# A change to a kernel

A Trainium2 kernel in Tile. Each change is traced through the code before it is run; then its result is given, and at the end why.

## The inputs

From the reference program:

~~~python
D_MODEL = 1024
BATCH = 1
SEQ = 256
DEPTH = 1
LRU_WIDTH = 512
LRU_BLOCKS = 8
LRU_BD = LRU_WIDTH // LRU_BLOCKS
LRU_C = 8.0
CONV_W = 4
DIFF_HEADS = 4
DIFF_HD = 64
DIFF_QBLK = 128
SWA_HEADS = 8
SWA_KV_HEADS = 2
SWA_GROUP = SWA_HEADS // SWA_KV_HEADS
SWA_HD = 64
WINDOW = 128
SWA_BLK = WINDOW
N_BRANCHES = 3
BRANCH_WIDTH = 512
REL_BUCKETS = 32
REL_MAX_DIST = 128
N_ATTN_HEADS = DIFF_HEADS + SWA_HEADS
N_EXPERTS = 32
TOP_K = 4
D_FF = 1024
SWIGLU_LIMIT = 7.0
SWIGLU_ALPHA = 1.702
MOE_BLK = 128
NORM_EPS = 1e-6
NEG_INF = -1e30
IN_SPLITS = (LRU_WIDTH, LRU_WIDTH,
             DIFF_HEADS * 2 * DIFF_HD, DIFF_HEADS * 2 * DIFF_HD, DIFF_HEADS * 2 * DIFF_HD,
             SWA_HEADS * SWA_HD, SWA_KV_HEADS * SWA_HD, SWA_KV_HEADS * SWA_HD,
             N_BRANCHES * D_MODEL)
IN_WIDTH = sum(IN_SPLITS)
MEM_LEN = 256
SSM_WIDTH = 512
SSM_GROUP = 16
SSM_GROUPS = SSM_WIDTH // SSM_GROUP
SSM_STATE = 64
DSA_HEADS = 8
DSA_HEAD_DIM = 64
IDX_HEADS = 4
IDX_DIM = 64
def setup_inputs(seed=0):
    out = dict(first_inputs(seed))
    for name, value in second_inputs(seed + 1).items():
        if name != "x":
            out[name + "_2"] = value
    return out
def setup_inputs(seed=0):
    import zlib
    import numpy as np
    out = dict(_drawn_inputs(seed))
    spreads = {}
    factors = {'norm_mix': 3.009,
     'lru_ba': 8.0,
     'lru_bx': 8.0,
     'diff_qnorm': 3.5,
     'diff_knorm': 8.0,
     'diff_subln': 3.221,
     'swa_qnorm': 6.079,
     'swa_knorm': 4.982,
     'swa_sinks': 5.72,
     'b1': 4.225,
     'b2': 5.015,
     'g_mem_2': 8.0,
     'lam_re_2': 200.0,
     'c_re_2': 175.616,
     'g_q_2': 30.292,
     'g_k_2': 28.281,
     'g_qm_2': 8.0,
     'g_km_2': 8.0,
     'b_expert_2': 34.092,
     'lam_im_2': 64.0,
     'log_dt_2': 64.0,
     'b_re_2': 64.0,
     'b_im_2': 64.0,
     'c_im_2': 64.0,
     'w_glu_2': 4.536,
     'g_ffn_2': 6.79,
     'b_group_2': 8.0}
    for name, (base, spread) in spreads.items():
        noise = np.random.default_rng([zlib.crc32(name.encode()), seed]).standard_normal(out[name].shape)
        drawn = base * np.exp(spread * noise) if base else spread * noise
        out[name] = jnp.asarray(drawn.astype(out[name].dtype))
    for name, factor in factors.items():
        out[name] = (out[name] * factor).astype(out[name].dtype)
    return out
~~~

## The kernel

This version passes the check below. Parts that the changes do not touch are left out, as marked.

~~~python
import math
from contextlib import ExitStack
import numpy as np
import concourse.bass as bass
import concourse.tile as tile
from concourse import mybir
from concourse._compat import with_exitstack
F32 = mybir.dt.float32
F32R = mybir.dt.float32r
BF = mybir.dt.bfloat16
I32 = mybir.dt.int32
AF = mybir.ActivationFunctionType
OP = mybir.AluOpType
AX = mybir.AxisListType
ET = mybir.EngineType
PSUM = bass.MemoryType.PSUM
# ... lines 17 to 21 left out
RMAGIC = 12582912.0
# ... lines 23 to 30 left out
def shape_constants():
    i = np.arange(128)
    inv = (1.0 / (np.float32(10000.0) ** (np.arange(0, 64, 2, dtype=np.float32) / np.float32(64)))).astype(np.float32)
    sel4 = np.zeros((128, 4))
    for j in range(4):
        sel4[32 * j, j] = 1
    parts = {
        "ident": np.eye(128), "anti": np.eye(128)[::-1], "strict": i[:, None] < i[None, :],
        "iota256": np.broadcast_to(np.arange(256), (128, 256)), "inv": np.broadcast_to(inv, (128, 32)), "sel4": sel4,
        "stack32": i[:, None] % 32 == np.arange(32)[None, :],
    }
    u = np.arange(383)
    d = 255 - u
    dd = np.clip(d, 0, 255)
    ratio = np.log(np.maximum(dd, 1).astype(np.float32) / np.float32(16)) / np.float32(math.log(128 / 16))
    large = 16 + (ratio * np.float32(16)).astype(np.int32)
    bucket = np.where(dd < 16, dd, np.minimum(large, 31))
    hot = np.zeros((33, 2, 383))
    for w, ok in enumerate((d >= 0, (d >= 0) & (d < 128))):
        hot[bucket[ok], w, u[ok]] = 1
        hot[32, w, ~ok] = 1
    return {k: np.asarray(v, np.float32) for k, v in parts.items()}, hot.reshape(33, 766).astype(np.float32)
def as_columns(v):
    return np.ascontiguousarray(np.asarray(v).reshape(-1, 128).T)
def twice(v):
    return np.tile(np.asarray(v).reshape(-1, 1), (2, 1))
def on_all(v):
    v = np.asarray(v).reshape(1, -1)
    return np.broadcast_to(v, (128, v.shape[1]))
def lay_out(g):
    consts, hot = shape_constants()
    first = {"c": as_columns(g["c"]), "norm_mix": as_columns(g["norm_mix"]), "b_ada": as_columns(g["b_ada"]),
             **{n: v for n, v in consts.items() if n != "anti"}}
    def blocks(w):
        m = np.zeros((128, 4, 128), np.float32)
# ... lines 66 to 68 left out
        return m.reshape(128, 512)
    second = {n: as_columns(g[n]) for n in ("norm_ffn", "conv_b", "conv_w", "lru_ba", "lru_bx", "lru_lambda", "diff_subln")}
# ... lines 71 to 78 left out
    e = np.arange(32)
# ... lines 80 to 83 left out
        for i, s0, m in group:
            places[i] = s0 + m
    for i, n in enumerate(places):
        rank[i] = next(order[n])
    route["key_row"], route["rank"], route["places"] = on_all(np.float32(key)), on_all(np.float32(rank)), on_all(np.float32(places))
# ... lines 89 to 95 stand in the diff
    ssm["g_km_2"] = as_columns(g["g_km_2"])
    ssm["g_q_2"] = on_all(g["g_q_2"])
    ssm["g_k_2"] = on_all(g["g_k_2"])
    route2 = {"g_ffn_2": as_columns(g["g_ffn_2"])}
    route2["b_route"] = np.concatenate([on_all(g["b_group_2"]), on_all(g["b_expert_2"])], 1)
    route2["w_route"] = np.concatenate([np.asarray(g["w_group_2"][0]), np.asarray(g["w_expert_2"][0])], 1).reshape(8, 128, 36).transpose(1, 0, 2).reshape(128, 288)
    for n in ("b_re_2", "b_im_2", "c_re_2", "c_im_2"):
        w = np.asarray(g[n][0])
        w = (w if n[0] == "b" else w.transpose(0, 2, 1)).reshape(4, 4, 2, 64, 16)
# ... lines 105 to 111 stand in the diff
    arrays = {n: np.concatenate(list(p.values()), 1) for n, p in packs.items()}
    spans = {}
    for n, p in packs.items():
        o = 0
        for k, v in p.items():
# ... lines 117 to 121 left out
def two_block_kernel(ctx: ExitStack, tc: tile.TileContext, A, spans, out, stop=None, dbg=None, only=None):
    nc = tc.nc
    PE, V, S, G = nc.tensor, nc.vector, nc.scalar, nc.gpsimd
# ... lines 125 to 136 left out
    def chunk(parts):
        i = next((i for i, r in enumerate(rings) if r[2] < r[1]), None)
# ... lines 139 to 168 left out
    packs = {}
    def load_pack(pool, name, eng):
        packs[name] = pool.tile(list(A[name].shape), F32, name=name)
# ... lines 172 to 175 left out
    def CW(name):
        pack, o, m = spans[name]
        return packs[pack][:, o:o + m]
    load_pack(const, "first", nc.sync)
    ident = CW("ident")
# ... lines 181 to 188 left out
        for _ in range(3):
# ... lines 190 to 198 left out
        V.tensor_scalar(n, n, RMAGIC, None, op0=OP.subtract)
# ... lines 200 to 211 left out
        V.scalar_tensor_tensor(y, q, 1.0, s, op0=OP.add, op1=OP.mult)
    def split(hi, lo, x, eng=None, scale=1.0, src=None):
        act(hi, x, AF.Copy, scale=scale)
        if isinstance(scale, float) and scale == 1.0:
            (eng or V).tensor_tensor(lo, x, hi.bitcast(F32), OP.subtract)
        else:
            V.scalar_tensor_tensor(lo, x, scale, hi.bitcast(F32), op0=OP.mult, op1=OP.subtract)
    class Weights:
# ... lines 220 to 228 left out
        def more(self, eng=G):
# ... lines 230 to 237 left out
        def product(self, ps, lhs, nk, done):
            hi, lo = lhs
            p = {}
            for h in range(0, nk, 4):
                for t in range(2):
                    for kk in range(4):
                        whi, wlo = self.ready[0 if t else kk]
                        k, tk = h + kk, slice(128 * t, 128 * t + 128)
# ... lines 246 to 256 left out
    class Lanes:
# ... lines 258 to 263 left out
        def quick(self, name, st):
            self.add(-1, name, st)
# ... lines 266 to 305 left out
            p = psp.tile([128, 2, 2, 128], F32, tag="tp", name="tp")
# ... lines 307 to 313 left out
            p = ps.tile([128, 512], F32, tag="tp", name="prow")
# ... lines 315 to 319 left out
    def mixer1(cx):
        ps = cx.enter_context(tc.tile_pool(name="psA", bufs=2, space=PSUM))
# ... lines 322 to 328 left out
        pa = main.enter_context(tc.tile_pool(name="pa1", bufs=1, side="right"))
# ... lines 330 to 349 left out
        with tc.tile_pool(name="t0", bufs=1, side="right") as t0:
# ... lines 351 to 364 left out
                pb = ps.tile([8, 383], F32, tag="tp", name="pb")
# ... lines 366 to 383 left out
            pc = ps.tile([128, 16], F32, tag="tp", name="pc")
# ... lines 385 to 396 left out
        pa = main.enter_context(tc.tile_pool(name="pa2", bufs=1, side="right"))
        sm = main.enter_context(tc.tile_pool(name="smA", bufs=2, side="right"))
# ... lines 399 to 408 left out
        def pair(name, tag):
# ... lines 410 to 412 left out
        lanes = Lanes(6)
# ... lines 414 to 427 left out
                p = ps.tile([128, 256], F32, tag="tp", name="pada")
# ... lines 429 to 434 left out
                p = ps.tile([128, 2], F32, tag="tp", name="pg2")
# ... lines 436 to 496 left out
            p = ps.tile([128, 4, 128], F32, tag="tp", name="tpq")
# ... lines 498 to 501 left out
        def on_tm(name, t, p):
# ... lines 503 to 524 left out
            elif name == "gr":
                q = sm.tile([128, 512], F32, tag="hq", name="hq")
                raw = sm.tile([128, 512], F32, tag="hsq", name="hsq", bufs=1)
# ... lines 528 to 534 left out
        def diff_stream(hp, b):
            yield from lanes.until("dq", "dk", "small")
            W = 128 * (b + 1)
            sc = [ps.tile([128, 2, 256], F32, tag="sc", name="sc") for _ in range(2)]
# ... lines 539 to 558 left out
            pt = ps.tile([128, 2, 2, 128], F32, tag="tp", name="tpa")
# ... lines 560 to 570 left out
            on = sm.tile([128, 256], F32, tag="on", name="on")
# ... lines 572 to 574 left out
            pt = ps.tile([128, 2, 128], F32, tag="tp", name="tpo")
# ... lines 576 to 578 left out
        def swa_stream(gp, b):
            yield from lanes.until("sq", "skv")
            W = 128 * (b + 1)
            sc = [ps.tile([128, 2, 256], F32, tag="sc", name="sc") for _ in range(2)]
# ... lines 583 to 611 left out
                pt = ps.tile([128, 2, 2, 128], F32, tag="tp", name="tpa")
# ... lines 613 to 627 left out
        def lru_stream():
# ... lines 629 to 631 left out
            cw = CW("conv_w")
# ... lines 633 to 641 left out
                p = ps.tile([128, 2, 256], F32, tag="sc", name="sc")
# ... lines 643 to 758 left out
    class Route:
# ... lines 760 to 769 left out
            self.one = pr.tile([128, 128], BF, name="one")
# ... lines 771 to 775 left out
        def turn(self, dc):
            for k2 in range(2 * dc, 2 * dc + 2):
                p = self.ps.tile([128, 2, 2, 128], F32, tag="tp", name="tp")
# ... lines 779 to 784 left out
                self.pl = self.ps.tile([128, 256], F32, tag="sc", name="pl")
# ... lines 786 to 791 left out
        def logits(self, lg, const):
# ... lines 793 to 796 left out
            m, same = (128, CW("stack32")) if n == 32 else (n, ident[0:n, 0:n])
            ls = self.pr.tile([m, 256], F32, name="rls")
            act(ls, self.pl[0:m, :], AF.Copy)
            p = self.ps.tile([128, 2, n], F32, tag="sc", name="pl2")
# ... lines 801 to 818 left out
            p = self.ps.tile([128, 2, 32], F32, tag="tp", name=tag + "pp")
# ... lines 820 to 822 left out
            pn = self.ps.tile([128, 32], F32, tag="tp", name=tag + "pn")
# ... lines 824 to 841 left out
        V.tensor_scalar(start, start, RMAGIC, None, op0=OP.add)
        V.tensor_scalar(start, start, RMAGIC, None, op0=OP.subtract)
        V.tensor_tensor_scan(end, ones.to_broadcast([128, 32]), start, 0.0, op0=OP.mult, op1=OP.add)
# ... lines 845 to 847 left out
    def static_phase(cx, name, hb, tri, wt, pos, items, groups, loads, n_up, w2_rows, up_part, bias, glu, up_shape, t_bufs, ahead, block, between=None, beside=None, finale=None, pos0=None):
# ... lines 849 to 852 left out
        iota = CW("iota256")
        def bank(tag):
            return psm.tile([128, 512], F32, tag=tag, name="p" + tag, bufs=t_bufs if tag == "t" else 1)
# ... lines 856 to 878 left out
        def turn(g, m, x, tag):
# ... lines 880 to 897 left out
        def collect(ys, p0, py, m):
            dw = 8 * m
            for d in range(128 // m):
                o_, i_ = ys[p0:p0 + m, dw * d:dw * d + dw], py[m * d:m * d + m, 0:dw]
# ... lines 902 to 909 left out
        def overflow():
# ... lines 911 to 923 left out
            with tc.For_i(0, count, 1):
# ... lines 925 to 948 left out
                py = bank("t")
# ... lines 950 to 969 left out
        for e in range(32):
# ... lines 971 to 977 left out
            for gi, p0, s0, m in segs[e]:
                if gi != gnow:
                    gnow, rows_ = gi, sum(x[2] for x in groups[gi])
# ... lines 981 to 1017 left out
            py = bank("t")
# ... lines 1019 to 1039 left out
    def setup_experts1():
# ... lines 1041 to 1046 left out
        pr = E1["route"].enter_context(tc.tile_pool(name="pr", bufs=1, side="right"))
# ... lines 1048 to 1052 left out
        E1.update(pm=pm, pr=pr, xT=xT, b1f=b1f, b1p=b1p, b2s=b2s)
# ... lines 1054 to 1079 left out
        p = ps.tile([128, 32], F32, tag="tp", name="pcr")
# ... lines 1081 to 1085 left out
    def finish_route1(ps, route):
# ... lines 1087 to 1100 left out
        pc = ps.tile([32, 1], F32, tag="tp", name="pcnt")
# ... lines 1102 to 1112 left out
        pi = ps.tile([128, 2, 32], F32, tag="tp", name="pids")
# ... lines 1114 to 1123 left out
        nm = pr.tile([128, 2], F32)
# ... lines 1125 to 1134 left out
        for _ in parts:
            pass
        pT = ps.tile([32, 2, 128], F32, tag="tp", name="pwt")
# ... lines 1138 to 1141 left out
        pp = ps.tile([32, 2, 128], F32, tag="tp", name="ppt")
# ... lines 1143 to 1146 left out
        po = ps.tile([128, 2, 2, 32], F32, tag="tp", name="porder")
# ... lines 1148 to 1154 left out
        E1.update(pos0=pos, pos=pos1, items=items, ids=id_int, b1sel=b1sel, e_col=e_col, wt=w1t, wtT=wtT, hb=route.parts, tri=route.tri)
# ... lines 1156 to 1159 left out
    def experts1(cx):
# ... lines 1161 to 1224 left out
        def finale(bank, mt):
# ... lines 1226 to 1228 left out
            for j in range(2):
                p = bank("u")
                for k in range(4):
                    PE.matmul(p[:, 128 * k:128 * k + 128], mc[:, 40 + 4 * j + k:41 + 4 * j + k].to_broadcast([128, 128]),
                              ident, start=True, stop=True)
                act(gf[:, 512 * j:512 * j + 512], p, AF.Copy)
# ... lines 1235 to 1247 left out
    def reduce_angle(n, r, ang):
        V.tensor_scalar(n, ang, 1.0 / TWO_PI, RMAGIC, op0=OP.mult, op1=OP.add)
        V.tensor_scalar(n, n, RMAGIC, None, op0=OP.subtract)
# ... lines 1251 to 1253 left out
    def sin_cos(sn, cs, r, half=3.1415925, scale=1.0):
        V.tensor_scalar(r, r, -half, half, op0=OP.max, op1=OP.min)
        act(sn, r, AF.Sin, scale=scale)
        act(cs, r, AF.Sin, scale=0.5 * scale)
        act(cs, cs, AF.Square)
        act(cs, cs, AF.Copy, scale=-2.0, bias=1.0)
    M2 = {}
    class Carve:
        def __init__(self, ap):
            self.ap, self.o = ap, 0
        def tile(self, shape, dt=F32, tag=None, name=None):
            n = int(np.prod(shape[1:]))
            v = self.ap[:, self.o:self.o + n]
            self.o += n
            if dt != F32:
                v = v.bitcast(dt)
            if len(shape) == 3:
                v = v.rearrange("p (a b) -> p a b", a=shape[1])
            return v
    def prepare2(bank):
        M2["stack"] = new_stack()
        pp = M2["stack"].enter_context(tc.tile_pool(name="pp", bufs=1))
        kmT = pp.tile([128, 4, 256], F32)
        vm = pp.tile([128, 2, 512], F32)
        rt = pp.tile([128, 3, 2, 2, 64], F32)
        cmax = pp.tile([128, 2, 256], F32)
        decay = pp.tile([128, 16], F32)
# ... lines 1281 to 1295 stand in the diff
        base = A["positions_2"]
        G.dma_start(pcol, base.rearrange("o (t p) -> p (o t)", p=128))
        prow = c1.tile([128, 256], I32)
        G.dma_start(prow, bass.AP(tensor=base.tensor, offset=base.offset, ap=[[0, 128], [1, 256]]))
        yield "vector"
        ms = c1.tile([128, 2])
        rs = c1.tile([128, 2])
        for t in range(2):
            act(mT[:, 4 * t:4 * t + 4, :].rearrange("p k d -> p (k d)"), memx[:, t, :], AF.Square, accum_out=ms[:, t:t + 1])
        rsqrt(c1, rs, ms, 1.0 / 1024, "nm")
        yield "vector"
        for t in range(2):
            V.tensor_scalar(memx[:, t, :], memx[:, t, :], rs[:, t:t + 1], None, op0=OP.mult)
        yield
        for k2 in range(4):
            p = bank("ut"[k2 % 2]).rearrange("p (k t n) -> p k t n", k=2, t=2)
            for kk in range(2):
                for t in range(2):
                    PE.transpose(p[:, kk, t, :], memx[:, t, 128 * (2 * k2 + kk):128 * (2 * k2 + kk) + 128], ident)
            for kk in range(2):
                k = 2 * k2 + kk
                V.tensor_scalar(mT[:, k, :], p[:, kk].rearrange("p a b -> p (a b)"), CW("g_mem_2")[:, k:k + 1], None, op0=OP.mult)
            if k2 % 2:
                yield
        for c in range(4):
            w = load_cols(A["w_mem_kv_2"][0], 256 * c, 256)
            p = bank("u").rearrange("p (t n) -> p t n", t=2)
            for t in range(2):
                for k in range(8):
                    PE.matmul(p[:, t, :], mT[:, k, 128 * t:128 * t + 128], w[:, k, :], start=(k == 0), stop=(k == 7))
            if c >= 2:
                act(vm[:, :, 256 * (c - 2):256 * (c - 2) + 256], p, AF.Copy)
            else:
                sq, q = memx[:, 0, 0:512], memx[:, 0, 512:1024]
                act(sq, p.rearrange("p t n -> p (t n)"), AF.Square)
                ms, rs = c1.tile([128, 4]), c1.tile([128, 4])
                V.tensor_reduce(ms, sq.rearrange("p (h d) -> p h d", d=128), AX.X, OP.add)
                rsqrt(c1, rs, ms, 1.0 / 128, "hr")
                V.tensor_tensor(q.rearrange("p (h d) -> p h d", d=128), p.rearrange("p t (h d) -> p (t h) d", d=128),
                                rs.unsqueeze(2).to_broadcast([128, 4, 128]), OP.mult)
                yield
                pt = bank("t")
                for i in range(4):
                    PE.transpose(pt[:, 128 * i:128 * i + 128], q[:, 128 * i:128 * i + 128], ident)
                for t in range(2):
                    act(kmT[:, 2 * c:2 * c + 2, 128 * t:128 * t + 128], pt[:, 256 * t:256 * t + 256].rearrange("p (h n) -> p h n", h=2),
                        AF.Copy, scale=CW("g_km_2"))
            yield "vector" if c == 3 else None
        c1 = Carve(memx[:, 1, :])
        halves = []
        for src, n in ((prow, 256), (pcol, 2)):
            for op, v in ((OP.arith_shift_right, 16), (OP.bitwise_and, 65535)):
                hf = c1.tile([128, n])
# ... lines 1349 to 1352 left out
        d1 = memx[:, 0, 0:256]
        d2 = memx[:, 0, 256:512]
        for t in range(2):
            V.tensor_scalar(d1, halves[0], halves[2][:, t:t + 1], 65536.0, op0=OP.subtract, op1=OP.mult)
            V.tensor_scalar(d2, halves[1], halves[3][:, t:t + 1], None, op0=OP.subtract)
            V.tensor_tensor(d1, d1, d2, OP.add)
            V.tensor_scalar(d1, d1, 0.0, 2.0, op0=OP.is_le, op1=OP.mult)
            V.tensor_scalar(cmax[:, t, :], d1, -1.0, 3e38, op0=OP.add, op1=OP.mult)
            yield "vector"
        posf = c1.tile([128, 2])
        V.tensor_copy(posf, pcol)
        ang, n_, sn, cs = (c1.tile([128, 2, 32]) for _ in range(4))
# ... lines 1365 to 1368 left out
        sin_cos(sn, cs, ang)
        yield "vector"
        for h in range(2):
            V.tensor_copy(rt[:, 0, :, 0, 32 * h:32 * h + 32], cs)
            V.tensor_scalar(rt[:, 0, :, 1, 32 * h:32 * h + 32], sn, 2.0 * h - 1.0, None, op0=OP.mult)
        for i, gn_ in ((1, "g_q_2"), (2, "g_k_2")):
            g_ = CW(gn_)
            for t in range(2):
                V.tensor_tensor(rt[:, i, t, 0, :], rt[:, 0, t, 0, :], g_, OP.mult)
                for h in range(2):
# ... lines 1379 to 1385 stand in the diff
        yield "vector"
        lr, li = CW("lam_re_2"), CW("lam_im_2")
        V.tensor_tensor(xr_, lr, dt, OP.mult)
        V.tensor_tensor(thr, li, dt, OP.mult)
        expm1_small(c1, q_, s2, xr_, "xr")
        yield "vector"
        V.scalar_tensor_tensor(decay, q_, 1.0, s2, op0=OP.add, op1=OP.mult)
        V.tensor_tensor(em1, q_, s2, OP.mult)
        V.tensor_scalar(s2, s2, -1.0, None, op0=OP.add)
        V.tensor_tensor(em1, em1, s2, OP.add)
# ... lines 1396 to 1398 left out
        V.tensor_scalar(turn_hi, thr, 32768.0 / TWO_PI, RMAGIC, op0=OP.mult, op1=OP.add)
        V.tensor_scalar(turn_hi, turn_hi, RMAGIC, 1.0 / 32768, op0=OP.subtract, op1=OP.mult)
        V.scalar_tensor_tensor(turn_lo, turn_hi, -PI_1, thr, op0=OP.mult, op1=OP.add)
        V.scalar_tensor_tensor(turn_lo, turn_hi, -PI_2, turn_lo, op0=OP.mult, op1=OP.add)
        V.tensor_scalar(turn_lo, turn_lo, 1.0 / TWO_PI, None, op0=OP.mult)
        V.tensor_tensor(turn, turn_hi, turn_lo, OP.add)
        act(sn2, thr, AF.Sin)
        yield "vector"
        act(cm, thr, AF.Sin, scale=0.5)
        V.tensor_tensor(cm, cm, cm, OP.mult)
        V.tensor_scalar(cm, cm, -2.0, None, op0=OP.mult)
        V.tensor_tensor(nre, em1, cm, OP.mult)
        V.tensor_tensor(nre, nre, em1, OP.add)
        V.tensor_tensor(nre, nre, cm, OP.add)
        V.tensor_tensor(nim, decay, sn2, OP.mult)
        V.tensor_tensor(den, lr, lr, OP.mult)
        V.tensor_tensor(em1, li, li, OP.mult)
        V.tensor_tensor(den, den, em1, OP.add)
        V.reciprocal(den, den)
        yield "vector"
        V.tensor_tensor(cre, nre, lr, OP.mult)
        V.tensor_tensor(em1, nim, li, OP.mult)
        V.tensor_tensor(cre, cre, em1, OP.add)
        V.tensor_tensor(cre, cre, den, OP.mult)
        V.tensor_tensor(cim, nim, lr, OP.mult)
        V.tensor_tensor(em1, nre, li, OP.mult)
# ... lines 1425 to 1450 stand in the diff
        if "stack" not in M2:
# ... lines 1452 to 1458 stand in the diff
        load_pack(pa, "third", S)
        hT = [pa.tile([128, 8, 256], F32R, name=f"hU{i}") for i in range(2)]
        gqm = pa.tile([128, 1], F32)
# ... lines 1462 to 1469 stand in the diff
            act(sq[:, :n], p, AF.Square)
            ms = sm.tile([128, nh], F32, tag="hms", name="hms")
            V.tensor_reduce(ms, sq[:, :n].rearrange("p (h d) -> p h d", d=dh), AX.X, OP.add)
            rs = sm.tile([128, nh], F32, tag="hrs", name="hrs")
            rsqrt(sm, rs, ms, 1.0 / dh, "hr")
            V.tensor_tensor(q, p.rearrange("p (h d) -> p h d", d=dh), rs.unsqueeze(2).to_broadcast([128, nh, dh]), OP.mult)
        w_in = A["w_in_2"][0]
        names = ("ssm", "dsa", "mem")
# ... lines 1478 to 1490 left out
        with tc.tile_pool(name="t1", bufs=1, side="right") as t1:
            x2 = dram.tile([128, 2, 1024], F32)
            G.dma_start(x2, xres)
            for part in range(4):
                W.more()
                transpose_feats(ps, xres, lambda k, i_: split(hT[0][:, k, :], hT[1][:, k, :], i_, scale=CW("g_mix_2")[:, k:k + 1]), (part,))
# ... lines 1497 to 1499 left out
            for t in range(2):
                act(square, xres[:, t, :], AF.Square, accum_out=ms[:, t:t + 1])
# ... lines 1502 to 1504 left out
        if stop == "pre2":
            dump(hT, kmT, vm, rt, cmax, decay, BT)
            return True
        pa = main.enter_context(tc.tile_pool(name="pc2", bufs=1, side="right"))
        sm = main.enter_context(tc.tile_pool(name="smC", bufs=2, side="right"))
        merged = xres
        kT = pa.tile([128, 1, 256], F32)
        qiT = pa.tile([128, 3, 256], F32)
# ... lines 1513 to 1520 stand in the diff
            o[name] = [pa.tile([128, 4, 256], F32R, tag=f"oo{i}", name=f"oo{i}", bufs=2) for i in range(2)]
        def rope(dst, src, nh, kind, t):
            cs_, sn_ = (rt[:, kind, t, i, :].unsqueeze(1).to_broadcast([128, nh, 64]) for i in range(2))
            y = hv(sm.tile([128, 512], F32, tag="hsq", name="ry", bufs=1))[:, :nh]
            for h in range(2):
                V.tensor_tensor(y[:, :, 32 * h:32 * h + 32], src[:, :, 32 - 32 * h:64 - 32 * h], sn_[:, :, 32 * h:32 * h + 32], OP.mult)
            V.tensor_tensor(dst, src, cs_, OP.mult)
            V.tensor_tensor(dst, dst, y, OP.add)
        def finish(q, nt, dst, gain, t):
            yield 2
            p = ps.tile([128, 4, 128], F32, tag="tp", name="tpq")
# ... lines 1532 to 1537 stand in the diff
            q = sm.tile([128, 512], F32, tag="hq", name="hq")
            if name == "idx":
                scale = rs[:, t:t + 1]
                act(q[:, 0:320], p[:, 128:448], AF.Copy, scale=scale)
                act(q[:, 384:448], p[:, 0:64], AF.Copy, scale=scale)
                act(vd[:, t, :], p[:, 64:128], AF.Copy, scale=scale)
                act(wis[:, t, :], p[:, 448:452], AF.Copy, scale=rs_idx[:, t:t + 1])
                rope(hv(q[:, 0:320]), hv(q[:, 0:320]), 5, 0, t)
                V.tensor_copy(q[:, 320:384], q[:, 256:320])
                lanes.quick("t:idx", finish(q, 3, qiT, 1.0, t))
                head_norm(q[:, 384:448], 1, 64, hv(q[:, 384:448]))
                rope(hv(q[:, 384:448]), hv(q[:, 384:448]), 1, 2, t)
                V.tensor_copy(q[:, 448:512], q[:, 384:448])
                lanes.quick("t:idx", finish(q[:, 384:512], 1, kT, 1.0, t))
# ... lines 1552 to 1558 stand in the diff
            if name == "q":
                head_norm(q, 8, 64, hv(q))
                rope(hv(q), hv(q), 8, 1, t)
                lanes.quick("t:q", finish(q, 4, heads_T[name], 0.125, t))
            else:
                head_norm(q, 4, 128, q.rearrange("p (h d) -> p h d", d=128))
                lanes.quick("t:qm", finish(q, 4, heads_T[name], gqm, t))
        def index_stream(t):
            yield from lanes.until("t:idx")
            sc = [ps.tile([128, 2, 256], F32, tag="sc", name="sc") for _ in range(2)]
            for i in range(2):
                for j in range(2):
                    PE.matmul(sc[j][:, i, :], qiT[64 * j:64 * j + 64, i, 128 * t:128 * t + 128], qiT[64 * j:64 * j + 64, 2, :],
                              start=True, stop=True)
            s_ = sm.tile([128, 2, 2, 256], F32, tag="s", name="s")
            for j in range(2):
                act(s_[:, j], sc[j], AF.Relu)
# ... lines 1576 to 1579 left out
            V.tensor_tensor(x, x, cmax[:, t, :], OP.min)
# ... lines 1581 to 1588 left out
            V.tensor_tensor(x, x, cmax[:, t, :], OP.min)
# ... lines 1590 to 1599 left out
        def turn(s_):
            out_ = []
            for a in range(2):
                pt = ps.tile([128, 2, 2, 128], F32, tag="tp", name="tpa")
                for j in range(2):
                    for kt in range(2):
                        PE.transpose(pt[:, j, kt, :], s_[:, j, a, 128 * kt:128 * kt + 128], ident)
                aT = sm.tile([128, 2, 2, 128], F32, tag="aT", name="aT", bufs=4)
                act(aT, pt, AF.Copy)
                out_.append(aT)
            return out_
        def dsa_stream(ip, t):
            yield from lanes.until("t:q")
            sc = [ps.tile([128, 2, 256], F32, tag="sc", name="sc") for _ in range(2)]
            for a in range(2):
                for j in range(2):
                    PE.matmul(sc[j][:, a, :], heads_T["q"][64 * j:64 * j + 64, 2 * ip + a, 128 * t:128 * t + 128], kT[64 * j:64 * j + 64, 0, :],
# ... lines 1617 to 1619 left out
            for j in range(2):
                V.tensor_tensor(s_[:, j], sc[j], selm[:, t, :].unsqueeze(1).to_broadcast([128, 2, 256]), OP.add)
# ... lines 1622 to 1624 left out
            aTs = turn(s_)
# ... lines 1626 to 1631 left out
            split(*(x[:, 2 * ip:2 * ip + 2, 128 * t:128 * t + 128] for x in o["dsa"]), po)
            yield
        def mem_stream(t):
            yield from lanes.until("t:qm")
            sc = [ps.tile([128, 2, 256], F32, tag="sc", name="sc") for _ in range(2)]
            s_ = sm.tile([128, 2, 2, 256], F32, tag="s", name="s")
            mx = sm.tile([128, 2, 2], F32, tag="mx", name="mx")
            for j in range(2):
                for a in range(2):
                    PE.matmul(sc[j][:, a, :], heads_T["qm"][:, 2 * a + j, 128 * t:128 * t + 128], kmT[:, 2 * a + j, :], start=True, stop=True)
                V.tensor_reduce(mx[:, j, :], sc[j], AX.X, OP.max, negate=True)
            soft((sc, s_), mx)
            lanes.left["qm"] -= 1
            yield 3
            aTs = turn(s_)
            yield
            po = ps.tile([128, 4, 128], F32, tag="o", name="po", bufs=1)
            for a in range(2):
                for j in range(2):
                    for kt in range(2):
                        PE.matmul(po[:, 2 * a + j, :], vm[:, kt, 128 * (2 * a + j):128 * (2 * a + j) + 128], aTs[a][:, j, kt, :],
                                  start=(kt == 0), stop=(kt == 1))
            split(*(x[:, :, 128 * t:128 * t + 128] for x in o["mem"]), po)
# ... lines 1655 to 1714 stand in the diff
            tg[n, dc] = pa.tile([128, 2, 512], F32, tag="tg", name="tg", bufs=2)
            return W.product(pj, hT, 8, lambda t, p: act(tg[n, dc][:, t, :], p, AF.Tanh, scale=rs_half[:, t:t + 1]))
        def branch(n, dc, first):
            def done(t, p):
                g, mv = tg[n, dc][:, t, :], merged[:, t, 512 * dc:512 * dc + 512]
# ... lines 1720 to 1725 left out
        def main3():
            first = True
            for what, *at in PLAN2:
                if what == "gate":
                    yield from gate(*at)
                elif what == "up":
# ... lines 1732 to 1735 left out
                    for dc in range(2):
                        for i, _ in enumerate(branch(n, dc, first)):
# ... lines 1738 to 1741 left out
                else:
# ... lines 1743 to 1746 left out
                    if name == "u":
                        lanes.add(3, "ssm", *(ssm_stream(ut) for ut in range(4)), glu_stream())
                        lanes.add(0, "idx", *(index_stream(t) for t in range(2)))
                    elif name == "qm":
                        pair("mem")
                        lanes.left["qm"] = 2
                        lanes.add(2, "mem", *(mem_stream(t) for t in range(2)))
                    elif name == "q":
                        pair("dsa")
                        lanes.add(0, "dsa", *(dsa_stream(ip, t) for t in range(2) for ip in range(2)))
        T = {}
        def start_tail():
            M2.pop("stack").close()
            T["stack"] = new_stack()
            tl = T["stack"].enter_context(tc.tile_pool(name="tailC", bufs=1))
            blocks = [column_blocks(A["w_out_2"][0], 512 * dc, 512) for dc in range(2)]
            used_up()
            T["w"] = W.after = Weights(tl, 5, [lambda dc=dc: blocks[dc] for dc in range(2)])
            T["m"] = [tl.tile([128, 8, 256], F32R, name=f"mT{i}") for i in range(2)]
            T["x"] = tl.tile([128, 2, 1024], F32, name="xin")
            G.dma_start(T["x"], x2)
# ... lines 1768 to 1799 left out
    def setup_experts2():
        E2["stack"], E2["route"] = new_stack(), new_stack()
        pm = E2["stack"].enter_context(tc.tile_pool(name="pn", bufs=1, side="right"))
        pr = E2["route"].enter_context(tc.tile_pool(name="pq", bufs=1, side="right"))
# ... lines 1804 to 1807 left out
        E2.update(pm=pm, pr=pr, gbc=gbc)
    def start_route2(ps):
        return Route(ps, E2["pm"], E2["pr"], CW("w_route").rearrange("p (k e) -> p k e", k=8), 36, CW("g_ffn_2"), E2["gbc"], E2["pr"].tile([128, 8, 256], F32, name="xT"))
    def finish_route2(ps, route):
# ... lines 1812 to 1831 left out
        nm = pr.tile([128, 2, 2], F32)
# ... lines 1833 to 1846 left out
        V.scalar_tensor_tensor(sw, sw, 0.5, gate, op0=OP.mult, op1=OP.mult)
        V.tensor_tensor(wt, wt, sw.unsqueeze(2).to_broadcast([128, 2, 32]), OP.mult)
        for _ in parts:
            pass
        E2.update(pos=pos, items=items, wt=wt, hb=route.parts, tri=route.tri)
    def experts2(cx):
        if not E2:
# ... lines 1854 to 1856 left out
            with tc.tile_pool(name="psS", bufs=2, space=PSUM) as ps:
# ... lines 1858 to 1897 left out
        if only and part.__name__ not in only:
# ... lines 1899 to 1907 left out
def kernel(**inputs):
# ... lines 1909 to 1912 left out
    packs, spans = packed(inputs)
# ... lines 1914 to 1923 left out
~~~

## The check

Each version is built for the chip and then run in the instruction-level simulator with its race detector on. The run must end, and the outputs must be finite and agree with the reference within bounds. A version can fail by a data race, a semaphore race, a deadlock, NaN or inf, wrong values, a read of memory that it has not written, or a refusal by the build. The simulator fills memory that was never written with NaN and refuses most reads of bytes that still belong to an earlier tile. Tile gives a tile its slot at its first write; tiles of one tag take their slots in the order in which the code first writes them, while other ready work may be reordered; a deadlock over slots is found when the kernel is built.

## Change 1, to the kernel above

~~~diff
--- before.py
+++ after.py
@@ -89,7 +89,7 @@
     route["key_col"] = np.tile(np.float32(key).reshape(32, 1), (4, 1))
     route["e_col"] = np.float32(np.arange(128).reshape(128, 1) % 32)
     route["w_router"] = np.asarray(g["w_router"][0]).reshape(8, 128, 32).transpose(1, 0, 2).reshape(128, 256)
-    third = {n: as_columns(g[n]) for n in ("g_mix_2", "d_skip_2")}
+    third = {n: as_columns(g[n]) for n in ("g_mix_2",)}
     ssm = {n: as_columns(g[n]) for n in ("g_mem_2", "lam_re_2", "lam_im_2")}
     ssm["log_dt_2"] = as_columns(np.repeat(np.asarray(g["log_dt_2"]).reshape(-1), 64))
     third["g_qm_2"] = as_columns(g["g_qm_2"])
@@ -105,7 +105,8 @@
         m = np.zeros((2, 64, 4, 4, 2, 16), np.float32)
         for q in range(2):
             m[q, :, :, :, q] = w[:, :, q].transpose(2, 0, 1, 3)
-        (ssm if n[0] == "b" else third)[n] = m.reshape(128, 512)
+        ssm[n] = m.reshape(128, 512)
+    ssm["d_pair_2"] = np.broadcast_to(np.asarray(g["d_skip_2"]).reshape(8, 2, 1, 32), (8, 2, 2, 32)).reshape(8, 128).T
     return {"first": first, "second": second, "route": route, "third": third, "ssm": ssm, "route2": route2}, hot
 def packed(g):
     packs, hot = lay_out(g)
@@ -1281,15 +1282,17 @@
         turn = pp.tile([128, 16], F32)
         turn_hi = pp.tile([128, 16], F32)
         turn_lo = pp.tile([128, 16], F32)
-        BT = pp.tile([128, 4, 2, 128], F32)
-        tab = pp.tile([128, 16, 2, 256], F32)
-        M2.update(kmT=kmT, vm=vm, rt=rt, cmax=cmax, decay=decay, BT=BT, tab=tab)
-        raw = tab.rearrange("p a b c -> p (a b c)")
-        memx = raw[:, 0:2048].rearrange("p (t d) -> p t d", t=2)
-        mT = raw[:, 2048:4096].rearrange("p (k d) -> p k d", k=8)
+        raw = pp.tile([128, 8192], F32, name="ssm_raw")
+        tab = raw[:, 0:4096].rearrange("p (a b c) -> p a b c", a=16, b=2)
+        BT = raw[:, 4096:6144].rearrange("p (a b c) -> p a b c", a=8, b=2)
+        CP = raw[:, 6144:8192].rearrange("p (b a t c) -> p b a t c", b=2, a=16, t=2)
+        KT = pp.tile([128, 8, 64], F32)
+        M2.update(kmT=kmT, vm=vm, rt=rt, cmax=cmax, decay=decay, BT=BT, tab=tab, CP=CP, KT=KT)
+        memx = raw[:, 4096:6144].rearrange("p (t d) -> p t d", t=2)
+        mT = raw[:, 6144:8192].rearrange("p (k d) -> p k d", k=8)
         n_ssm = A["ssm"].shape[1]
-        packs["ssm"] = raw[:, 4096:4096 + n_ssm]
-        c1 = Carve(raw[:, 4096 + n_ssm:8192])
+        packs["ssm"] = raw[:, 4096 - n_ssm:4096]
+        c1 = Carve(raw[:, 0:4096 - n_ssm])
         G.dma_start(memx, A["mem_2"].rearrange("o (t p) d -> p (o t) d", p=128))
         G.dma_start(packs["ssm"], A["ssm"])
         pcol = c1.tile([128, 2], I32)
@@ -1379,7 +1382,7 @@
                     V.tensor_tensor(rt[:, i, t, 1, 32 * h:32 * h + 32], rt[:, 0, t, 1, 32 * h:32 * h + 32],
                                     g_[:, 32 - 32 * h:64 - 32 * h], OP.mult)
             yield "vector"
-        c1 = Carve(raw[:, 0:4096])
+        c1 = Carve(raw[:, 0:4096 - n_ssm])
         v16 = lambda: c1.tile([128, 16])
         dt, xr_, thr, q_, s2, em1, sn2, cm, nre, nim, den, cre, cim = (v16() for _ in range(13))
         exp_small(c1, dt, CW("log_dt_2"), "dt")
@@ -1425,26 +1428,76 @@
         V.tensor_tensor(cim, cim, em1, OP.subtract)
         V.tensor_tensor(cim, cim, den, OP.mult)
         yield
-        bre = CW("b_re_2").rearrange("p (s c) -> p s c", c=32)
-        bim = CW("b_im_2").rearrange("p (s c) -> p s c", c=32)
-        crb = cre.unsqueeze(2).to_broadcast([128, 16, 32])
-        cib = cim.unsqueeze(2).to_broadcast([128, 16, 32])
-        m1, m2 = c1.tile([128, 16, 32]), c1.tile([128, 16, 32])
+        l1r, l1i, l2r, l2i, dre, dim = (v16() for _ in range(6))
+        V.tensor_scalar(cm, cm, 1.0, None, op0=OP.add)
+        V.tensor_tensor(l1r, decay, cm, OP.mult)
+        V.tensor_tensor(l1i, decay, sn2, OP.mult)
+        def times(zr, zi, ar, ai, br, bi):
+            V.tensor_tensor(zr, ar, br, OP.mult)
+            V.tensor_tensor(em1, ai, bi, OP.mult)
+            V.tensor_tensor(zr, zr, em1, OP.subtract)
+            V.tensor_tensor(zi, ar, bi, OP.mult)
+            V.tensor_tensor(em1, ai, br, OP.mult)
+            V.tensor_tensor(zi, zi, em1, OP.add)
+        times(l2r, l2i, l1r, l1i, l1r, l1i)
+        times(dre, dim, cre, cim, l1r, l1i)
+        V.tensor_tensor(decay, decay, decay, OP.mult)
+        for x in (turn, turn_hi, turn_lo):
+            V.tensor_scalar(x, x, 2.0, None, op0=OP.mult)
+        yield "vector"
+        bre, bim, cre_, cng_ = (CW(n).rearrange("p (s c) -> p s c", c=32) for n in ("b_re_2", "b_im_2", "c_re_2", "c_im_2"))
+        V.tensor_scalar(cng_, cng_, -1.0, None, op0=OP.mult)
+        def wide(x):
+            return x.unsqueeze(2).to_broadcast([128, 16, 32])
+        PB = CP
+        m2 = c1.tile([128, 16, 32])
         for c, (p1, p2, op) in enumerate(((bre, bim, OP.subtract), (bim, bre, OP.add))):
-            V.tensor_tensor(m1, p1, crb, OP.mult)
-            V.tensor_tensor(m2, p2, cib, OP.mult)
-            V.tensor_tensor(m1, m1, m2, op)
-            p = bank("u").rearrange("p (u n) -> p u n", u=4)
-            for ut in range(4):
-                PE.transpose(p[:, ut, :], m1[:, 4 * ut:4 * ut + 4, :].rearrange("p a b -> p (a b)"), ident)
-            V.tensor_copy(BT[:, :, c, :], p)
-            yield "vector" if c else None
+            for tk, (fr, fi) in enumerate(((dre, dim), (cre, cim))):
+                m1 = PB[:, c, :, tk, :]
+                V.tensor_tensor(m1, p1, wide(fr), OP.mult)
+                V.tensor_tensor(m2, p2, wide(fi), OP.mult)
+                V.tensor_tensor(m1, m1, m2, op)
+            yield "vector"
+        for c in range(2):
+            for h in range(2):
+                p = bank("u").rearrange("p (u n) -> p u n", u=4)
+                for i in range(4):
+                    PE.transpose(p[:, i, :], PB[:, c, 8 * h + 2 * i:8 * h + 2 * i + 2, :, :].rearrange("p a t c -> p (a t c)"), ident)
+                V.tensor_copy(BT[:, 4 * h:4 * h + 4, c, :], p)
+                yield
+        p = bank("u").rearrange("p (u n) -> p u n", u=8)
+        for s in range(16):
+            pair, q = divmod(s, 2)
+            for t_in in range(2):
+                for t_out in range(t_in, 2):
+                    for c, cw in enumerate((cre_, cng_)):
+                        PE.matmul(p[64 * q + 32 * t_in:64 * q + 32 * t_in + 32, pair, 32 * t_out:32 * t_out + 32],
+                                  PB[:, c, s, 1 - (t_out - t_in), :], cw[:, s, :], start=(c == 0), stop=(c == 1))
+        V.memset(KT, 0.0)
+        for q in range(2):
+            for t_in in range(2):
+                rows_ = slice(64 * q + 32 * t_in, 64 * q + 32 * t_in + 32)
+                V.tensor_copy(KT[rows_, :, 32 * t_in:64], p[rows_, :, 32 * t_in:64])
+        same = c1.tile([128, 64])
+        V.tensor_tensor(same, ident[:, 0:64], ident[:, 64:128], OP.add)
+        yield "vector"
+        for pair in range(8):
+            V.scalar_tensor_tensor(KT[:, pair, :], same, CW("d_pair_2")[:, pair:pair + 1], KT[:, pair, :], op0=OP.mult, op1=OP.add)
+        yield "vector"
+        for tk, (fr, fi) in enumerate(((l1r, l1i), (l2r, l2i))):
+            for c, (p1, p2, op) in enumerate(((cre_, cng_, OP.add), (cng_, cre_, OP.subtract))):
+                m1 = CP[:, c, :, tk, :]
+                V.tensor_tensor(m1, p1, wide(fr), OP.mult)
+                V.tensor_tensor(m2, p2, wide(fi), OP.mult)
+                V.tensor_tensor(m1, m1, m2, op)
+            yield "vector"
+        iota = CW("iota256")[:, 0:128]
         for s in range(16):
             sn, cs = tab[:, s, 0, :], tab[:, s, 1, :]
-            V.tensor_scalar(sn, CW("iota256"), turn[:, s:s + 1], RMAGIC, op0=OP.mult, op1=OP.add)
+            V.tensor_scalar(sn, iota, turn[:, s:s + 1], RMAGIC, op0=OP.mult, op1=OP.add)
             V.tensor_scalar(sn, sn, RMAGIC, None, op0=OP.subtract)
-            V.scalar_tensor_tensor(cs, CW("iota256"), turn_hi[:, s:s + 1], sn, op0=OP.mult, op1=OP.subtract)
-            V.scalar_tensor_tensor(cs, CW("iota256"), turn_lo[:, s:s + 1], cs, op0=OP.mult, op1=OP.add)
+            V.scalar_tensor_tensor(cs, iota, turn_hi[:, s:s + 1], sn, op0=OP.mult, op1=OP.subtract)
+            V.scalar_tensor_tensor(cs, iota, turn_lo[:, s:s + 1], cs, op0=OP.mult, op1=OP.add)
             sin_cos(sn, cs, cs, 0.4999999, TWO_PI)
             yield "vector"
     def mixer2(cx):
@@ -1452,7 +1505,7 @@
             with tc.tile_pool(name="psp", bufs=1, space=PSUM) as psp:
                 for _ in prepare2(lambda tag: psp.tile([128, 512], F32, tag=tag, name=tag)):
                     pass
-        kmT, vm, rt, cmax, decay, BT, tab = (M2[n] for n in ("kmT", "vm", "rt", "cmax", "decay", "BT", "tab"))
+        kmT, vm, rt, cmax, decay, BT, tab, CP, KT = (M2[n] for n in ("kmT", "vm", "rt", "cmax", "decay", "BT", "tab", "CP", "KT"))
         ps = cx.enter_context(tc.tile_pool(name="psC", bufs=2, space=PSUM))
         main = new_stack()
         pa = main.enter_context(tc.tile_pool(name="pc1", bufs=1, side="right"))
@@ -1462,8 +1515,6 @@
         gq4 = pa.tile([128, 1], F32)
         V.memset(gq4, 0.25)
         V.tensor_scalar(gqm, CW("g_qm_2"), 128.0 ** -0.5, None, op0=OP.mult)
-        cneg = CW("c_im_2")
-        V.tensor_scalar(cneg, cneg, -1.0, None, op0=OP.mult)
         def head_norm(p, nh, dh, q):
             n = nh * dh
             sq = sm.tile([128, 512], F32, tag="hsq", name="hsq", bufs=1)
@@ -1513,8 +1564,9 @@
         vd = pa.tile([128, 2, 64], F32)
         wis = pa.tile([128, 2, 4], F32)
         selm = pa.tile([128, 2, 256], F32)
-        uT = pa.tile([128, 4, 256], F32)
-        wglu = tab[:, 0:4].rearrange("p a b c -> p a (b c)")
+        uS = pa.tile([128, 8, 128], F32)
+        yT = pa.tile([128, 4, 256], F32)
+        wglu = tab[:, 0:8].rearrange("p (k a) b c -> p k (a b c)", k=4)
         o, heads_T = {}, {}
         lanes = Lanes(5)
         def pair(name):
@@ -1532,6 +1584,16 @@
             for i in range(nt):
                 PE.transpose(p[:, i, :], q[:, 128 * i:128 * i + 128], ident)
             act(dst[:, :, 128 * t:128 * t + 128], p[:, :nt, :], AF.Copy, scale=gain)
+        def finish_u(q, t):
+            yield 2
+            p = ps.tile([128, 4, 128], F32, tag="tp", name="tpu")
+            for i in range(4):
+                PE.transpose(p[:, i, :], q[:, 128 * i:128 * i + 128], ident)
+            for i in range(4):
+                for tk in range(2):
+                    r = 64 * (i % 2) + 32 * tk
+                    act(uS[r:r + 32, :, 64 * t:64 * t + 64].rearrange("p (u h) c -> p h u c", h=2)[:, i // 2],
+                        p[32 * i:32 * i + 32].rearrange("p u (c a) -> p a u c", a=2)[:, tk], AF.Copy)
         def hv(ap):
             return ap.rearrange("p (h d) -> p h d", d=64)
         def on_tm(name, t, p):
@@ -1552,7 +1614,7 @@
                 return
             act(q, p, AF.Copy, scale=rs[:, t:t + 1])
             if name == "u":
-                lanes.quick("t:u", finish(q, 4, uT, 1.0, t))
+                lanes.quick("t:u", finish_u(q, t))
                 return
             if t == 0:
                 heads_T[name] = pa.tile([128, 4, 256], F32, tag="heads", name="heads")
@@ -1655,60 +1717,72 @@
             yield
         def ssm_stream(ut):
             yield from lanes.until("t:u")
-            py = ps.tile([128, 256], F32, tag="py", name="py", bufs=1)
-            for i in range(4):
-                s = 4 * ut + i
-                sn, cs = (tab[:, s, j, :].unsqueeze(1).to_broadcast([128, 2, 256]) for j in range(2))
-                bu = ps.tile([128, 2, 256], F32, tag="sc", name="bu")
-                for c in range(2):
-                    PE.matmul(bu[:, c, :], BT[32 * i:32 * i + 32, ut, c, :], uT[32 * i:32 * i + 32, ut, :], start=True, stop=True)
-                m1 = sm.tile([128, 2, 256], F32, tag="m1", name="m1")
-                m2 = sm.tile([128, 2, 256], F32, tag="m2", name="m2")
+            py = ps.tile([128, 2, 128], F32, tag="py", name="py", bufs=1)
+            for h in range(2):
+                pair = 2 * ut + h
+                sn, cs = (tab[:, 2 * pair:2 * pair + 2, j, :].unsqueeze(2).to_broadcast([128, 2, 2, 128]) for j in range(2))
+                bu = ps.tile([128, 2, 2, 128], F32, tag="sc", name="bu")
+                for q in range(2):
+                    for c in range(2):
+                        PE.matmul(bu[:, q, c, :], BT[64 * q:64 * q + 64, pair, c, :], uS[64 * q:64 * q + 64, pair, :], start=True, stop=True)
+                m1 = sm.tile([128, 2, 2, 128], F32, tag="m1", name="m1")
+                m2 = sm.tile([128, 2, 2, 128], F32, tag="m2", name="m2")
                 V.tensor_tensor(m1, bu, cs, OP.mult)
                 V.tensor_tensor(m2, bu, sn, OP.mult)
-                V.tensor_tensor(m1[:, 0], m1[:, 0], m2[:, 1], OP.add)
-                V.tensor_tensor(m1[:, 1], m1[:, 1], m2[:, 0], OP.subtract)
-                z = sm.tile([128, 2, 256], F32, tag="z", name="z")
-                for c in range(2):
-                    V.tensor_tensor_scan(z[:, c], decay[:, s:s + 1].to_broadcast([128, 256]), m1[:, c], 0.0, op0=OP.mult, op1=OP.add)
-                V.tensor_tensor(m1, z, cs, OP.mult)
-                V.tensor_tensor(m2, z, sn, OP.mult)
-                V.tensor_tensor(z[:, 0], m1[:, 0], m2[:, 1], OP.subtract)
-                V.tensor_tensor(z[:, 1], m1[:, 1], m2[:, 0], OP.add)
+                V.tensor_tensor(m1[:, :, 0], m1[:, :, 0], m2[:, :, 1], OP.add)
+                V.tensor_tensor(m1[:, :, 1], m1[:, :, 1], m2[:, :, 0], OP.subtract)
+                z = sm.tile([128, 2, 2, 129], F32, tag="z", name="z")
+                V.memset(z[:, :, :, 0:1], 0.0)
+                zs = z[:, :, :, 1:129]
+                for q in range(2):
+                    for c in range(2):
+                        V.tensor_tensor_scan(zs[:, q, c], decay[:, 2 * pair + q:2 * pair + q + 1].to_broadcast([128, 128]), m1[:, q, c], 0.0, op0=OP.mult, op1=OP.add)
                 yield
-                def project(s=s, i=i, z=z):
-                    for c, nm in enumerate(("c_re_2", "c_im_2")):
-                        PE.matmul(py[32 * i:32 * i + 32, :], CW(nm)[:, 32 * s:32 * s + 32], z[:, c], start=(c == 0), stop=(c == 1))
-                if i:
+                V.tensor_tensor(m1, zs, cs, OP.mult)
+                V.tensor_tensor(m2, zs, sn, OP.mult)
+                V.tensor_tensor(zs[:, :, 0], m1[:, :, 0], m2[:, :, 1], OP.subtract)
+                V.tensor_tensor(zs[:, :, 1], m1[:, :, 1], m2[:, :, 0], OP.add)
+                yield
+                def project(pair=pair, h=h, z=z):
+                    for q in range(2):
+                        o_ = py[64 * q:64 * q + 64, h, :]
+                        PE.matmul(o_, KT[64 * q:64 * q + 64, pair, :], uS[64 * q:64 * q + 64, pair, :], start=True, stop=False)
+                        for c in range(2):
+                            PE.matmul(o_, CP[:, c, 2 * pair + q].rearrange("p t c -> p (t c)"), z[:, q, c, 0:128], start=False, stop=(c == 1))
+                if h:
                     late()
                 late = project
                 yield
             yield
             late()
-            y = uT[:, ut, :]
-            V.scalar_tensor_tensor(y, y, CW("d_skip_2")[:, ut:ut + 1], py, op0=OP.mult, op1=OP.add)
             g = sm.tile([128, 512], F32, tag="hsq", name="sa", bufs=1)[:, 0:256]
-            V.tensor_tensor(g, y, y, OP.mult)
+            y = py.rearrange("p a b -> p (a b)")
+            act(g, y, AF.Square)
             V.tensor_scalar(g, g, 0.044715, 1.0, op0=OP.mult, op1=OP.add)
             V.tensor_tensor(g, g, y, OP.mult)
             act(g, g, AF.Tanh, scale=math.sqrt(2.0 / math.pi))
-            V.scalar_tensor_tensor(y, g, 1.0, y, op0=OP.add, op1=OP.mult)
+            V.scalar_tensor_tensor(uS[:, 2 * ut:2 * ut + 2, :].rearrange("p a b -> p (a b)"), g, 1.0, y, op0=OP.add, op1=OP.mult)
             if ut == 1:
                 S.dma_start(wglu, A["w_glu_2"][0].rearrange("(k p) f -> p k f", p=128))
         def glu_stream():
             tt = [sm.tile([128, 2, 256], F32, tag="m1", name="gt") for i in range(2)]
+            for i in range(4):
+                for tk in range(2):
+                    r = 64 * (i % 2) + 32 * tk
+                    act(yT[32 * i:32 * i + 32, :, 128 * tk:128 * tk + 128],
+                        uS[r:r + 32].rearrange("p (u h) c -> p h u c", h=2)[:, i // 2], AF.Copy)
             yield 8
             for i in range(4):
                 p = ps.tile([128, 2, 256], F32, tag="sc", name="pgl")[:, 0]
                 for k in range(4):
-                    PE.matmul(p, wglu[:, k, 128 * i:128 * i + 128], uT[:, k, :], start=(k == 0), stop=(k == 3))
+                    PE.matmul(p, wglu[:, k, 128 * i:128 * i + 128], yT[:, k, :], start=(k == 0), stop=(k == 3))
                 act(tt[i // 2][:, i % 2], p, AF.Tanh, scale=0.25)
                 yield 4
             pair("ssm")
             for i in range(4):
                 g = tt[i // 2][:, i % 2]
-                V.scalar_tensor_tensor(g, g, 1.0, uT[:, i, :], op0=OP.add, op1=OP.mult)
-                split(*(x[:, i, :] for x in o["ssm"]), g, scale=gq4)
+                V.scalar_tensor_tensor(g, g, 1.0, yT[:, i, :], op0=OP.add, op1=OP.mult)
+                split(*(x[:, i, :].rearrange("p (c a) -> p c a", a=2) for x in o["ssm"]), g.rearrange("p (a c) -> p c a", a=2), scale=gq4)
         tg = {}
         pj = pj_tiles(ps, 2)
         def gate(n, dc):
~~~

### Trace

1. Hunks in order.
- `lay_out`: `d_skip_2` leaves `third`; `c_re_2`, `c_im_2` move to `ssm`; `d_pair_2` [128, 8] is added.
- `prepare2` head: one tile `raw` [128, 8192] holds `tab` 0:4096, `BT` 4096:6144 and `CP` 6144:8192. `memx` aliases `BT`, `mT` aliases `CP`, the pack ends at 4096. New tile `KT`.
- Second `Carve`: narrowed to `0:4096 - n_ssm`.
- Tables: two tokens per step; `PB`, `BT`, `KT`, `CP` built in bank "u"; `tab` rows 128 long.
- `mixer2`: unpacks `CP`, `KT`; the `cneg` negation moves to `prepare2`.
- `uT` becomes `uS` and `yT`; `wglu` views `tab[:, 0:8]`.
- `finish_u`: tag "tp", ScalarE copies into `uS`.
- `ssm_stream`: tags "py", "sc", "m1", "m2", "z"; new matmul slices.
- `glu_stream`: reads `yT`, permutes columns.

2. Layout of `raw`. `n_ssm` = 8 + 16·3 + 1 + 64 + 64 + 4·512 + 8 = 2241, so the pack is 1855:4096 and `c1` has 1855 columns. The second carve takes 19·16 + 512 (`m2`) + 64 (`same`) = 880, plus helper tiles whose lines are left out. SBUF grows by `KT` 2 KiB, `uS` 4 KiB, less the old `BT` 4 KiB; the total cannot be formed.

3. Do the aliases clash? `PB` is written after the last matmul reading `mT`. `BT` is written after the `cmax` loop and the rope angles have used `memx`. The `tab` loop overwrites carve and pack last, reading only `turn*` (pool `pp`) and `iota256`. `CW("g_km_2")`, `g_q_2`, `d_pair_2` and `cre_` are all read earlier in program order. All are views of one tile, whose accesses Tile tracks. The aliasing holds.

4. `KT` matmuls. Output is 32 partitions from 64q + 32·t_in, columns 64·pair + 32·t_out. s=0: partitions 0:32 columns 0:32, then 32:64; partitions 32:64 columns 32:64. s=15: partitions 64:96 and 96:128, columns up to 512. Each group of two closes before the next `start=True`. The Trainium skill, "PSUM — Partial Sum Buffer", states that a first matmul clears bits only and leaves data. Both operands span 128 partitions, so there is a single row tile. The copies read `p[rows_, :, 32 * t_in:64]`, exactly the written blocks; `V.memset(KT, 0.0)` covers the rest. `same` is 1 at (p, p mod 64), and `d_pair_2[64q+32t+c, pair]` is d of channel 64·pair + 32q + c. That is the skip term for s = 2·pair + q.

5. Layout of `uS`. In `finish_u`, partition 32i + c of `p[:, u, :]` is channel 128u + 32i + c, so s = 4u + i, pair = 2u + i//2, q = i % 2. The destination selects h = i//2 and rows 64(i%2) + 32tk. Token 128t + 2c + a goes to column 64t + c. With t = 0, 1 every byte is written. `BT[:, pair, c, :]` has rows (a, t, c) = 64q + 32tk + c, matching. tk=0 carries B̄λ and tk=1 carries B̄, right for the state after the second token. `decay` squared and `turn` doubled match the two-token step. `z[:, q, c, 0:128]` begins with the memset zero column, so chunk k reads the previous state, through Cλ and Cλ². For `CP`, c=0 gives Cr·fr − Ci·fi, and c=1 gives −Ci·fr − Cr·fi, the negated imaginary part. The arithmetic agrees.

6. The `bu` matmuls. `bu = ps.tile([128, 2, 2, 128], F32, tag="sc")` is 512 fp32 per partition, 2 KiB, exactly one bank. The loop issues
`PE.matmul(bu[:, q, c, :], BT[64 * q:64 * q + 64, pair, c, :], uS[64 * q:64 * q + 64, pair, :], ...)`.
For ut=0, h=0 the trips are:
- q=0, c=0: operands on partitions 0:64, columns 0:128.
- q=0, c=1: partitions 0:64, columns 128:256.
- q=1, c=0: partitions 64:128, columns 256:384.
- q=1, c=1: partitions 64:128, columns 384:512.

All four write all 128 output partitions, so all four quadrants of the one bank.

7. Do the q=0 and q=1 writes come from different row tiles? The Trainium skill, "TensorE: Matmul & The Clock Gate", takes the row position from where the operands start in SBUF, here row 0 and row 64. It also states that matmuls in distinct row groups run concurrently, a few nanoseconds apart. The PSUM page states that different row tiles may not access one bank at the same time, that software must synchronise them, and that such writes raise the collision error.

8. Does anything separate trip 2 from trip 3? They are neighbours on TensorE with no instruction or `yield` between. They write disjoint columns and neither reads what the other produces. Tile gives two TensorE instructions on one bank queue order only, which does not suffice across row tiles. In-order start and end does not prevent overlap: each streams 128 columns. The old code allocated a fresh `bu` per row tile `32 * i`, with both matmuls on the same rows. `index_stream` and `dsa_stream` keep `64 * j` rows in separate tiles `sc[j]`. The change removes that separation. The conflict stands on each of the 8 pairs, first at pair 0.

9. `project`. For q=0 the `KT` matmul uses rows 0:64 into partitions 0:64; for q=1 rows 64:128 into partitions 64:128, disjoint quadrants, with full-row `CP` matmuls between. Each group opens with `start=True` and closes before the next opens in those quadrants. h=1 clears bits but leaves the h=0 data in columns 0:128. Any hazard between the 64-row and 128-row matmuls would come after step 8, since `z` depends on `bu`.

10. Remaining places. `V.tensor_tensor(g, g, y, OP.mult)` and the final `scalar_tensor_tensor` take one PSUM input each, which is legal. `act(g, y, AF.Square)` and the VectorE reads of `py` are chained through `g`. `wglu` covers `raw[:, 0:2048]`, which is s = 0..7, finished at ut == 1. Two `z` tiles are live against `bufs=2`. `yT` is fully written before the GLU matmuls, with column 128tk + c, and `split` maps that to token 2c + a. `uS[:, 2ut:2ut+2]` is overwritten only after `late()` has read it. The `Lanes` scheduling lines are left out.

11. Weighing. Values, aliases and shapes check out. One fault remains, independent of schedule: back-to-back matmuls from row tiles 0 and 64 into the single bank of `bu`, with nothing ordering them beyond the queue. A build refusal for space or a partition-shifted copy cannot be shown from the printed lines. The forecast is a PSUM bank conflict at the first `ssm_stream` trip.

Verdict before the run: it fails with a data race (chance of passing: 14 in 100).

### Result

The version failed with a data race.

~~~text
PsumBankConflict: PSUM bank conflict (core 0): PE WRITE(bu_10606) and the earlier PE WRITE(bu_10606) both use PSUM bank 4, partitions 0-31, and nothing orders them: the earlier instruction is PE instruction #8062 and engine PE is only synchronized with PE instructions through #8052. PSUM collision: two Tensor Engine matmuls from different row tiles (stationary operands at SBUF partitions 0 and 64, tiling mode 64x128) write the same PSUM bank quadrant (partitions 0-127 and 0-127) without ordering. The PE array runs different row tiles of one tiling mode concurrently; on trn2 this is NRT error 1004 (PSUM_COLLISION) at 4 or more fp32 columns per matmul and silently wrong sums at 1-2 columns.
Prior Instruction I-10608 :  PE Matmult out=[dt.float32@bu_10606_set+128:[[512, 128], [1, 128]]] in=[dt.float32@uS_10122_set:[[1024, 64], [1, 128]], dt.float32@ssm_raw_7837_set+4224:[[8192, 64], [1, 128]]] start_tensor_calc=True stop_tensor_calc=True tile_size=(64, 128) tile_position=(0, 0) 
Current Instruction I-10609 :  PE Matmult out=[dt.float32@bu_10606_set+256:[[512, 128], [1, 128]]] in=[dt.float32@uS_10122_set+65536:[[1024, 64], [1, 128]], dt.float32@ssm_raw_7837_set+528384:[[8192, 64], [1, 128]]] start_tensor_calc=True stop_tensor_calc=True tile_size=(64, 128) tile_position=(64, 0) 
~~~

## Trying a fix

Steps 6 to 8 found it: I-10608 is q=0, c=1 (columns 128:256) and I-10609 is q=1, c=0 (columns 256:384), from rows 0 and 64, both into bank 4. Each q needs its own PSUM tile, as `sc[j]` has; `project` already uses disjoint quadrants.

~~~diff
--- before.py
+++ after.py
@@ -1722,12 +1722,13 @@
                 pair = 2 * ut + h
                 sn, cs = (tab[:, 2 * pair:2 * pair + 2, j, :].unsqueeze(2).to_broadcast([128, 2, 2, 128]) for j in range(2))
-                bu = ps.tile([128, 2, 2, 128], F32, tag="sc", name="bu")
+                bu = [ps.tile([128, 2, 128], F32, tag="sc", name="bu") for _ in range(2)]
                 for q in range(2):
                     for c in range(2):
-                        PE.matmul(bu[:, q, c, :], BT[64 * q:64 * q + 64, pair, c, :], uS[64 * q:64 * q + 64, pair, :], start=True, stop=True)
+                        PE.matmul(bu[q][:, c, :], BT[64 * q:64 * q + 64, pair, c, :], uS[64 * q:64 * q + 64, pair, :], start=True, stop=True)
                 m1 = sm.tile([128, 2, 2, 128], F32, tag="m1", name="m1")
                 m2 = sm.tile([128, 2, 2, 128], F32, tag="m2", name="m2")
-                V.tensor_tensor(m1, bu, cs, OP.mult)
-                V.tensor_tensor(m2, bu, sn, OP.mult)
+                for q in range(2):
+                    V.tensor_tensor(m1[:, q], bu[q], cs[:, q], OP.mult)
+                    V.tensor_tensor(m2[:, q], bu[q], sn[:, q], OP.mult)
                 V.tensor_tensor(m1[:, :, 0], m1[:, :, 0], m2[:, :, 1], OP.add)
                 V.tensor_tensor(m1[:, :, 1], m1[:, :, 1], m2[:, :, 0], OP.subtract)
~~~

Two live tiles never share a bank, so rows 0 and 64 no longer meet in one. Tag "sc" has two slots and the attention streams already take both at once; both `bu` tiles are read before the next `yield`, so a slot deadlock is unlikely and PSUM does not grow. What remains is a fault hidden behind this one: the mixed 64-row and 128-row matmuls in `project`, the GLU permutation or a numeric bound. Chance of passing: 77 in 100.

The patched version passed the check.

The patch cures the fault: `bu[0]` and `bu[1]` separate the row tiles, and the simulator accepts the scan, `project` and the GLU permutation behind them; the patched version was not run on a chip. "Each q needs its own PSUM tile" is too strong, since a synchronisation between the two would also do. Given up: one slot of "sc" left free, and two wide multiplies, now four. The simulator reports no other place; whether a chip accepts the mixed row sizes in `project` is not shown.

## Why change 1 failed

The rule comes from the Trainium skill, "PSUM — Partial Sum Buffer": TensorE writes from different row tiles of one tiling mode must not reach one bank and quadrant unsynchronised. The earlier kernel was protected because it allocated a fresh `bu` for each row tile `32 * i`.

A chip would be harmed: at 128 columns per matmul, above the threshold of 4, the skill page gives error 1004.

The trace in hindsight. Steps 6 to 8 decided the case and hold.

Step 1 is wrong that `PB` and `CP` are built in bank "u": VectorE writes both directly in SBUF, in the bytes of `CP`. Only the transposes behind `BT` and the products behind `KT` pass through that bank.

Step 2 rested on left-out helper tiles and omitted the 1028 columns that `third` loses. Step 10 rested on left-out `Lanes` lines. The first run reached `ssm_stream`, which settles the build doubts of step 11 (space, partition-shifted copies).

Step 9 left open a hazard between the 64-row `KT` matmul and the 128-row `CP` matmuls into `py`. The patched version keeps that sequence and the simulator accepts it. The skill's measurement is of row tiles of one tiling mode, so it does not cover this sequence.

To carry over. When a change regroups matmuls with partition-sliced operands into one PSUM tile, list the operand start partition and output quadrants of each matmul per bank. Different row tiles of one tiling mode must not write the same quadrants of one bank without a synchronisation between them; separate PSUM tiles or disjoint quadrants avoid it.
